# A change to a kernel

A Trainium2 kernel in raw Bass. Each change is traced through the code before it is run; then its result is given, and at the end why.

## The inputs

From the reference program:

~~~python
D_MODEL = 2048
BATCH = 1
SEQ = 256
DEPTH = 1
CHUNK = 64
Q_BLOCK = 128
HEAD_DIM = 128
SB_HEADS = 8
DN_HEADS = 8
SB_WIDTH = SB_HEADS * HEAD_DIM
DN_WIDTH = DN_HEADS * HEAD_DIM
MIX_WIDTH = SB_WIDTH + DN_WIDTH
SHORT_CONV = 4
FFN_CONV = 3
D_FF = 5632
IN_COLS = 3 * SB_WIDTH + 4 * DN_WIDTH + 2 * DN_HEADS
EPS = 1e-6
kernel_name = "sb_gdn_hybrid_convffn_block"
_drawn_inputs = setup_inputs
def setup_inputs(seed: int = 0) -> dict:
    key = jax.random.key(seed)
    ks = jax.random.split(key, 20)
    f32 = jnp.float32
    nrm = lambda k, shape, s: jax.random.normal(k, shape, f32) * s
    gain = lambda k, shape: 1.0 + 0.05 * jax.random.normal(k, shape, f32)
    dt = jnp.exp(jax.random.uniform(ks[5], (DEPTH, DN_HEADS), f32, math.log(1e-3), math.log(1e-1)))
    return {
        "x": jax.random.normal(ks[0], (BATCH, SEQ, D_MODEL), f32),
        "w_in": nrm(ks[1], (DEPTH, D_MODEL, IN_COLS), D_MODEL ** -0.5),
        "sb_out_gain": gain(ks[2], (DEPTH, HEAD_DIM)),
        "dn_conv_w": nrm(ks[3], (DEPTH, SHORT_CONV, 3 * DN_WIDTH), SHORT_CONV ** -0.5),
        "dn_a_log": jnp.log(jax.random.uniform(ks[4], (DEPTH, DN_HEADS), f32, 1.0, 16.0)),
        "dn_dt_bias": dt + jnp.log(-jnp.expm1(-dt)),
        "dn_out_gain": gain(ks[6], (DEPTH, HEAD_DIM)),
        "w_out": nrm(ks[7], (DEPTH, MIX_WIDTH, D_MODEL), MIX_WIDTH ** -0.5),
        "ln_mix_pre": gain(ks[8], (DEPTH, D_MODEL)),
        "ln_mix_post": gain(ks[9], (DEPTH, D_MODEL)),
        "w_up": nrm(ks[10], (DEPTH, D_MODEL, 2 * D_FF), D_MODEL ** -0.5),
        "ffn_conv_w": nrm(ks[11], (DEPTH, FFN_CONV, 2 * D_FF), FFN_CONV ** -0.5),
        "ffn_conv_b": nrm(ks[12], (DEPTH, 2 * D_FF), 0.01),
        "w_down": nrm(ks[13], (DEPTH, D_FF, D_MODEL), D_FF ** -0.5),
        "ln_ffn_pre": gain(ks[14], (DEPTH, D_MODEL)),
        "ln_ffn_post": gain(ks[15], (DEPTH, D_MODEL)),
    }
def setup_inputs(seed=0):
    import zlib
    import numpy as np
    out = dict(_drawn_inputs(seed))
    spreads = {}
    factors = {'dn_out_gain': 2.669, 'ffn_conv_b': 7.09}
    for name, (base, spread) in spreads.items():
        noise = np.random.default_rng([zlib.crc32(name.encode()), seed]).standard_normal(out[name].shape)
        drawn = base * np.exp(spread * noise) if base else spread * noise
        out[name] = __import__('jax').numpy.asarray(drawn.astype(out[name].dtype))
    for name, factor in factors.items():
        out[name] = (out[name] * factor).astype(out[name].dtype)
    return out
~~~

## The kernel

This version passes the check below. Parts that the changes do not touch are left out, as marked.

~~~python
from contextlib import ExitStack
import numpy as np
import concourse.bass as bass
from concourse import mybir
P = 128
T = 256
D = 2048
KT = D // P
DFF = 5632
FT = DFF // P
HEADS = 8
NJ = T // P
EPS = 1e-6
QSCALE = float(P) ** -0.5
# ... lines 15 to 19 left out
RING = 8
AHEAD = 6
BATCHES = 2
BH = HEADS // BATCHES
IN_GROUPS = 14
# ... lines 25 to 32 left out
DOWN_CHUNKS = 2 * HALF_CHUNKS
CHUNKS = IN_CHUNKS + OUT_CHUNKS + UP_CHUNKS + DOWN_CHUNKS
LEVELS = 7
# ... lines 36 to 51 stand in the diff
    f32 = mybir.dt.float32
    f32r = mybir.dt.float32r
    ALU = mybir.AluOpType
    ACT = mybir.ActivationFunctionType
    ctx = ExitStack()
    with ctx:
# ... lines 58 to 66 left out
        ident = sb("ident", [P, P])
        ones = sb("ones", [P, P])
        gains = sb("gains", [P, 4, KT])
        hgains = sb("hgains", [P, 2])
# ... lines 71 to 80 left out
        base = (nc.sbuf_base + 63) // 64 * 64
        xhl = nc.alloc_sbuf_tensor_at("xhl", [P, KT, 2, T], f32r, offset=base)
# ... lines 83 to 86 left out
        arena = nc.alloc_sbuf_tensor_at("arena", [P, room], f32, offset=base)
        act = nc.alloc_sbuf_tensor_at("ffn_act", [P, FT, 2, T], f32r, offset=base)
        used = [0]
        def cut(n):
            a = used[0]
            used[0] += n
            assert used[0] <= room, (used[0], room)
            return arena[:, a:a + n]
        proj = cut(56 * T).rearrange("p (n t) -> p n t", t=T)
        tmat = cut(UNITS * P).rearrange("p (u n) -> p u n", n=P)
        tmatT = cut(UNITS * P).rearrange("p (u n) -> p u n", n=P)
        ltri = cut(UNITS * P).rearrange("p (u n) -> p u n", n=P)
        qa = cut(UNITS * P).rearrange("p (u n) -> p u n", n=P)
        kb = cut(2 * T).rearrange("p (b t) -> p b t", t=T)
        dm = cut(2 * T).rearrange("p (b t) -> p b t", t=T)
        lmask = cut(LEVELS * P).rearrange("p (l n) -> p l n", n=P)
        xb = cut(2 * 4 * P).rearrange("p (b u n) -> p b u n", b=2, n=P)
# ... lines 104 to 109 stand in the diff
        squ = full
        small = xb[0:8, :, :, :].rearrange("p b u n -> p (b u n)").rearrange("p (r t) -> p r t", t=T)
        small2 = bb[0:8, :, :, :].rearrange("p b u n -> p (b u n)").rearrange("p (r t) -> p r t", t=T)
        conv = proj[:, 52:56, :]
        mixo = arena[:, 0:KT * T].rearrange("p (n t) -> p n t", t=T)
# ... lines 115 to 122 left out
        ps = [ctx.enter_context(nc.psum_tensor(f"bank{i}", [P, 512], f32)) for i in range(8)]
# ... lines 124 to 128 left out
        bank_free = sem("bank_free")
# ... lines 130 to 134 left out
        def s(name):
            if name not in T_:
                T_[name] = sem(name)
            return T_[name]
        sums = [0]
        def square_sum(pool, step, src, k, buf, slot):
            if k == 0:
                if sums[0]:
                    pool.wait_ge(s("ss_mm"), sums[0])
                ins = pool.tensor_tensor(ssum[:, :], src[:, k, :], src[:, k, :], ALU.mult)
                sums[0] += 1
            else:
                step(pool.tensor_tensor(buf[:, slot, :], src[:, k, :], src[:, k, :], ALU.mult))
                ins = pool.tensor_tensor(ssum[:, :], ssum[:, :], buf[:, slot, :], ALU.add)
            if k == KT - 1:
# ... lines 150 to 162 stand in the diff
            b, r = divmod(i, 4)
            t0 = 8 * (r // 2) + BH * b + 2 * (r % 2)
            return proj[:, t0:t0 + 2, :]
        def eg(h):
            return tmat[:, h % BH, :]
        def flat(v):
# ... lines 169 to 207 stand in the diff
        @block.sync
        def _(sp):
            for q in range(NX):
# ... lines 211 to 223 left out
        def _(pool):
            n = [0]
            def step(ins):
                n[0] += 1
                ins.then_inc(s("pool_step"), 1)
                pool.wait_ge(s("pool_step"), n[0])
            pool.memset(ones[:, :], 1.0).then_inc(const_ready, 1)
            step(pool.memset(ident[:, :], 0.0))
            pool.affine_select(out=ident[:, :], in_=ident[:, :], compare_op=ALU.not_equal, fill=1.0, base=0,
                               pattern=[[-1, P]], channel_multiplier=1).then_inc(const_ready, 1)
# ... lines 234 to 239 stand in the diff
                m = lmask[:, lv, :].rearrange("p (a b r) -> p a b r", b=2, r=w)
                step(pool.memset(lmask[:, lv, :], 1.0))
                step(pool.affine_select(out=m, in_=m, compare_op=ALU.is_ge, fill=0.0, base=-1,
                                        pattern=[[0, na], [1, 2], [0, w]], channel_multiplier=0))
                step(pool.affine_select(out=m, in_=m, compare_op=ALU.is_ge, fill=0.0, base=0,
                                        pattern=[[-2 * w, na], [0, 2], [0, w]], channel_multiplier=1))
                pool.affine_select(out=m, in_=m, compare_op=ALU.is_ge, fill=0.0, base=w - 1,
                                   pattern=[[2 * w, na], [0, 2], [0, w]], channel_multiplier=-1
# ... lines 248 to 252 left out
            for b in range(BATCHES):
                for i in range(4 * b, 4 * b + 4):
# ... lines 255 to 262 left out
                    pool.tensor_tensor(l2_squares(i).rearrange("p (a t) -> p a t", t=T), l2_pair(i), l2_pair(i),
                                       ALU.mult).then_inc(s("qk_sq"), 1)
                for h in range(BH * b, BH * b + BH):
                    pool.wait_ge(s("dexp"), h + 1)
                    d = dm[:, h % 2, :].rearrange("p (j c) -> p j c", j=2)
                    pool.affine_select(out=d, in_=d, compare_op=ALU.is_ge, fill=0.0, base=0,
                                       pattern=[[0, 2], [1, P]], channel_multiplier=-1).then_inc(s("dmask"), 1)
            pool.wait_ge(bank_free, 4 + 4 * (8 + HEADS // GROUP))
            for h in range(HEADS):
                pool.tensor_scalar(proj[:, 32 + h, :], proj[:, 32 + h, :], QSCALE, 0.0, ALU.mult, ALU.add
                                   ).then_inc(s("sbq"), 1)
            pool.wait_ge(s("dn_done"), 1)
            step(pool.memset(xb[:, 0, 0, :], -1.0))
# ... lines 276 to 294 stand in the diff
            for k in range(KT):
                pool.wait_ge(s("h_tile"), k + 1)
                square_sum(pool, step, res, k, squ[:, 0:2, :], k % 2)
# ... lines 298 to 303 left out
            with pool.Fori(0, UP_STEPS) as i:
                for q in range(GROUP):
                    pool.wait_ge(s("act_hi"), i * 4 + (q + 1))
                    pool.tensor_tensor(act[:, bass.ds(i * 4 + q, 1), 1, :].rearrange("p a t -> p (a t)"),
                                       prod[:, q % 2, :],
                                       act[:, bass.ds(i * 4 + q, 1), 0, :].rearrange("p a t -> p (a t)").bitcast(f32),
                                       ALU.subtract).then_inc(s("act_lo"), 1)
# ... lines 311 to 314 left out
        def _(act_e):
# ... lines 316 to 353 left out
            def follow(place):
                while at[0] < place:
                    at[0] += 1
                    p = at[0]
                    g, r = divmod(p, 16)
                    if p < 16 * IN_GROUPS:
                        split(g, AHEAD + r)
                    if (p - 13) % 16 < GROUP and 13 <= p < 16 * IN_GROUPS + 1:
                        group_halves((p - 13) // 16, (p - 13) % 16)
                    if r == 10 and 1 <= g <= 8:
                        t0 = GROUP_TILE[g - 1]
                        if g % 4:
                            act_e.wait_ge(s("conv_done"), 4 * (g - 1 - (g - 1) // 4) + 4)
                            src = conv[:, :, :]
                        else:
                            act_e.wait_ge(bank_free, 4 * g + 4)
                            src = proj[:, t0:t0 + 4, :]
                        nc.scalar.activation(proj[:, t0:t0 + 4, :], src, ACT.Silu).then_inc(s("silu_done"), 1)
            follow(0)
            n = [0]
            def step(ins):
                n[0] += 1
                ins.then_inc(s("act_step"), 1)
                act_e.wait_ge(s("act_step"), n[0])
            act_e.wait_ge(s("ba_done"), 1)
            nc.scalar.activation(small[:, 0, :], ps[4][0:8, 0:T], ACT.Exp, scale=-1.0).then_inc(s("eb"), 1)
# ... lines 380 to 382 left out
            nc.scalar.activation(gate[:, 2:3], gate[:, 0:1], ACT.Exp).then_inc(s("ga"), 1)
            nc.scalar.activation(small2[:, 0, :], small[:, 3, :], ACT.Ln, bias=1.0).then_inc(s("ga"), 1)
            follow(4)
            act_e.wait_ge(s("gc_ready"), 2)
            nc.scalar.activation(small2[:, 1, :], rows[:, 1, :], ACT.Exp).then_inc(s("eg_row"), 1)
            nc.scalar.activation(rows[:, 3, 0:P], rows[:, 1, 0:P], ACT.Exp, scale=-1.0, bias=rows[:, 1, P - 1:P]
# ... lines 389 to 399 stand in the diff
                    nc.scalar.activation(dm[:, h % 2, :], dm[:, h % 2, :], ACT.Exp).then_inc(s("dexp"), 1)
                    nc.scalar.activation(eg(h), ps[4 + h % 2][:, T + P:2 * T], ACT.Exp).then_inc(s("eg_ready"), 1)
                for i in range(2 * LEVELS * b, 2 * LEVELS * (b + 1)):
                    follow(PLACE["x", i] + 1)
# ... lines 404 to 406 left out
                    nc.scalar.activation(xb[:, i % 2, :, :], ps[4][:, :] if i % 2 == 0 else ps[5][:, :], ACT.Copy
                                         ).then_inc(s("x_sb"), 1)
                follow(PLACE["w", b] + 1)
                act_e.wait_ge(s("w_mm"), b + 1)
                nc.scalar.activation(neg_w, ps[5][:, :], ACT.Copy, scale=-1.0).then_inc(s("w_sb"), 1)
# ... lines 412 to 460 stand in the diff
                act_e.wait_ge(s(inv), 1)
                nc.scalar.activation(rstd[:, :], vrow[:, :], ACT.Sqrt).then_inc(s(rs), 1)
            for k in range(KT):
                act_e.wait_ge(s("hn_f"), k + 1)
                nc.scalar.activation(xhl[:, k, 0, :], full[:, k, :], ACT.Copy).then_inc(s("hn_hi"), 1)
# ... lines 466 to 471 left out
            def act_hi(i, q):
                act_e.wait_ge(s("prod_ready"), i * 4 + (q + 5))
                nc.scalar.activation(act[:, bass.ds(i * 4 + q, 1), 0, :].rearrange("p a t -> p (a t)"),
                                     prod[:, q % 2, :], ACT.Copy).then_inc(s("act_hi"), 1)
# ... lines 476 to 515 left out
        def _(dve):
            V = nc.vector
            n = [0]
            def step(ins):
                n[0] += 1
                ins.then_inc(s("dve_step"), 1)
                dve.wait_ge(s("dve_step"), n[0])
# ... lines 523 to 562 left out
            def follow(place):
                while at[0] < place:
                    at[0] += 1
                    p = at[0]
                    g, r = divmod(p, 16)
                    if p < 16 * IN_GROUPS:
                        split(g, AHEAD + r)
                    if (p - 13) % 16 < GROUP and 13 <= p < 16 * IN_GROUPS + 1:
                        g_, j = divmod(p - 13, 16)
                        if g_ == IN_GROUPS - 1 and j == 0:
                            dve.wait_ge(s("silu_done"), 8)
                        added(4 * g_ + j, j, j, proj[:, GROUP_TILE[g_] + j, :])
                    if r in (1, 3, 5, 7) and 1 <= g <= 7 and g != 4:
                        conv_tile(g - 1, r // 2)
# ... lines 577 to 584 left out
            for j in range(NJ):
                V.tensor_tensor_scan(rows[:, 1, j * P:(j + 1) * P], small[:, 2, 0:P], small[:, 1, j * P:(j + 1) * P],
                                     0.0, ALU.mult, ALU.add).then_inc(s("gc_ready"), 1)
            dve.wait_ge(s("eg_row"), 1)
            V.tensor_tensor(rows[:, 2, :], rows[:, 0, :], small2[:, 1, :], ALU.mult).then_inc(s("bg_row"), 1)
            follow(11)
# ... lines 591 to 606 stand in the diff
                    follow(PLACE["bc", h] + 1)
                    dve.wait_ge(s("bc_mm"), h + 1)
# ... lines 609 to 612 left out
                    for j in range(NJ):
                        ins = V.tensor_scalar(dm[:, b, j * P:(j + 1) * P], ps[4 + b][:, T + j * P:T + (j + 1) * P],
                                              cols[:, j, h:h + 1], 0.0, ALU.subtract, ALU.min)
                    ins.then_inc(s("ddiff"), 1)
# ... lines 617 to 651 left out
                for i in range(i0, i0 + 2 * LEVELS):
# ... lines 653 to 655 left out
                    for t_, bank in ((tmat, 6), (tmatT, 7)):
# ... lines 657 to 659 left out
                        ins = V.tensor_tensor(v, v, ps[bank][:, :], ALU.subtract)
                    ins.then_inc(s("t_ready"), 1)
                    if i + 3 < i0 + 2 * LEVELS:
                        level_b(i + 3)
                follow(PLACE["u", batch] + 1)
                dve.wait_ge(s("u_mm"), batch + 1)
                V.tensor_copy(v_new[0], ps[4][:, :]).then_inc(s("v0_sb"), 1)
# ... lines 667 to 701 stand in the diff
                for j in range(GROUP):
                    if j:
                        split(g, AHEAD + 12 + j)
                    dve.wait_ge(half_ready, g * 4 + (j + 1))
                    V.tensor_tensor(mixo[:, bass.ds(g * 4 + (j - 4 * IN_GROUPS), 1), :].rearrange("p a t -> p (a t)"),
                                    ps[j][:, 0:T], halfs[j % 4], ALU.add).then_inc(bank_free, 1)
                    dve.wait_ge(bank_free, g * 4 + (j + 5))
                    V.memset(mark[:, 0:1], 0.0).then_inc(s("mixo_tile"), 1)
            def inverse(idx, name, bank):
                dve.wait_ge(s("ss_mm"), idx)
                step(V.tensor_scalar(vrow[:, :], ps[bank][:, 0:T], 1.0 / D, EPS, ALU.mult, ALU.add))
                V.reciprocal(vrow[:, :], vrow[:, :]).then_inc(s(name), 1)
# ... lines 714 to 800 left out
        def _(pe):
# ... lines 802 to 824 left out
            for k in range(KT):
                last = M(ps[5][0:8, 0:T], wba[:, k, 8:16], full[:, k, :], start=(k == 0), stop=(k == KT - 1))
# ... lines 827 to 829 left out
            def follow(place):
                while at[0] < min(place, 16 * IN_GROUPS):
                    g, r = divmod(at[0], 16)
                    at[0] += 1
                    tile_piece(g, r)
            def x_mm(i):
# ... lines 836 to 841 left out
                    pe.wait_ge(s("x_sb"), i - 1)
                for u in range(4):
# ... lines 844 to 849 stand in the diff
            for n_, (r, j) in enumerate(((1, 0), (1, 1), (0, 0), (0, 1), (2, 1), (3, 0))):
# ... lines 851 to 868 stand in the diff
                    follow(PLACE["bc", h])
                    pe.wait_ge(s("l2_done"), 4 * b_ + 4)
# ... lines 871 to 873 left out
                    M(ps[4 + b][:, :], sel[:, h, :], rows[:, 0:2, :].rearrange("p r t -> p (r t)"),
                      start=True, stop=True).then_inc(s("bc_mm"), 1)
                    follow(PLACE["a", h])
                    pe.wait_ge(s("kb_ready"), h + 1)
# ... lines 878 to 884 stand in the diff
                        last = M(ps[6 + b][:, j * T + P:(j + 1) * T], proj[:, 8 + h, cs], proj[:, h, cs],
                                 start=True, stop=True)
                    last.then_inc(s("a_mm"), 1)
                    follow(PLACE["tok", h])
                    pe.wait_ge(s("qd_ready"), h + 1)
                    pe.wait_ge(s("silu_done"), 4 * b_ + 3)
                    for x_, t_ in ((0, 16 + h), (1, 8 + h)):
                        for j in range(NJ):
                            last = nc.tensor.transpose(ps[6 + b][:, (2 * x_ + j) * P:(2 * x_ + j + 1) * P],
                                                       proj[:, t_, j * P:(j + 1) * P], ident[:, :])
                    last.then_inc(s("tok_mm"), 1)
                follow(PLACE["x", i0])
                pe.wait_ge(s("t_init"), b_ + 1)
                pe.wait_ge(s("tok_sb"), BH * (b_ + 1))
# ... lines 899 to 921 left out
                for i, h in enumerate(heads):
                    c = slice(i * P, (i + 1) * P)
                    last = M(ps[5][:, c], proj[:, 8 + h, P:T], tmatT[:, 2 * i + 1, :], start=True, stop=True)
                last.then_inc(s("w_mm"), 1)
                follow(PLACE["s", b_])
                pe.wait_ge(s("v0_sb"), b_ + 1)
                for i, h in enumerate(heads):
                    c = slice(i * P, (i + 1) * P)
                    last = M(ps[6][:, c], proj[:, 8 + h, 0:P], v_new[0][:, c], start=True, stop=True)
                last.then_inc(s("s_mm"), 1)
                follow(PLACE["v1", b_])
                pe.wait_ge(s("w_sb"), b_ + 1)
                pe.wait_ge(s("s_sb"), b_ + 1)
                for i, h in enumerate(heads):
                    c = slice(i * P, (i + 1) * P)
                    M(ps[7][:, c], tmatT[:, 2 * i + 1, :], proj[:, 16 + h, P:T], start=True, stop=False)
                    last = M(ps[7][:, c], neg_w[:, c], state[:, c], start=False, stop=True)
                last.then_inc(s("v1_mm"), 1)
                follow(PLACE["o", BH * b_])
                pe.wait_ge(s("v1_sb"), b_ + 1)
                for i, h in enumerate(heads):
# ... lines 943 to 1000 stand in the diff
                pe.wait_ge(s("ss_ready"), i + 1)
                M(ps[4][:, 0:T], ones[:, :], ssum[:, :], start=True, stop=True
# ... lines 1003 to 1009 left out
            def down_chunk(c, k, slot, first, lastc, hf):
                for j in range(DOWN_TILES):
# ... lines 1012 to 1014 left out
                    if first and (hf or j < 4):
                        pe.wait_ge(bank_free, (DC + j + 1) if hf == 0 else (DC + j + 5))
# ... lines 1017 to 1081 left out
~~~

## The check

Each version is built for the chip and then run in the instruction-level simulator with its race detector on. The run must end, and the outputs must be finite and agree with the reference within bounds. A version can fail by a data race, a semaphore race, a deadlock, NaN or inf, wrong values, a read of memory that it has not written, or a refusal by the build. The simulator fills memory that was never written with NaN and refuses most reads of bytes that still belong to an earlier tile. The race detector takes semaphore waits and drains, with what follows from them, as order. Queue order serves between TensorE's matmuls and transposes, except in the row-tile case below; on another engine it does not order a compute instruction's write after an earlier compute instruction's read, whatever the distance. It also counts as data races, when nothing orders them, two engines on one PSUM bank and 32-partition quadrant, reads included; two matmuls from different row tiles of one tiling mode into one bank and quadrant; and two Pool instructions in which different Q7 cores both read or both write the same 16 partitions, the cores being counted from each operand's start partition. A wait on an engine's compute instruction covers its earlier compute instructions. Most reads of SBUF or PSUM bytes last written under another tensor's name are refused, padding included.

## Change 1, to the kernel above

~~~diff
--- before.py
+++ after.py
@@ -36,16 +36,20 @@
 UNITS = BH * NJ
 GROUP_TILE = [8 * r + BH * b for b in range(BATCHES) for r in range(4)] + [32 + 4 * g for g in range(6)]
 PLACE = {}
-for _b, (_l2, _hd, _inv, _rec) in enumerate(((46, 56, 75, 113), (134, 143, 162, 200))):
+for _b, _l2 in enumerate((50, 131)):
+    _hd, _inv, _rec = _l2 + 9, _l2 + 23, _l2 + 57
     for _i in range(4):
-        PLACE["l2", 4 * _b + _i] = _l2 + 2 * _i
-        for _n, _name in enumerate(("bc", "a", "tok")):
-            PLACE[_name, BH * _b + _i] = _hd + 4 * _i + 2 * _n
+        PLACE["l2", 4 * _b + _i] = _l2 + _i
+        PLACE["l2b", 4 * _b + _i] = _l2 + 5 + _i
+        for _n, _name in ((0, "bc"), (2, "a"), (3, "tok")):
+            PLACE[_name, BH * _b + _i] = _hd + 3 * _i + _n
         PLACE["o", BH * _b + _i] = _rec + 9 + 2 * _i
-        PLACE["norm", BH * _b + _i] = _rec + 12 + 2 * _i
+        PLACE["norm", BH * _b + _i] = _rec + 11 + 2 * _i
+    for _i in range(2):
+        PLACE["normb", 2 * _b + _i] = _rec + 20 + 2 * _i
     for _i in range(2 * LEVELS):
-        PLACE["x", 2 * LEVELS * _b + _i] = _inv + 5 * _i // 2
-        PLACE["y", 2 * LEVELS * _b + _i] = _inv + 5 * _i // 2 + 4
+        PLACE["x", 2 * LEVELS * _b + _i] = _inv + 9 * _i // 4
+        PLACE["y", 2 * LEVELS * _b + _i] = _inv + 9 * _i // 4 + 3
     for _name, _n in (("u", 0), ("w", 1), ("s", 3), ("v1", 6)):
         PLACE[_name, _b] = _rec + _n
 def hybrid_block_kernel(nc, x, wts, w_ba, norm_gains, head_gains, dn_conv, dn_gate, ffn_cw, ffn_cb, out):
@@ -104,6 +108,8 @@
         bb = cut(2 * 4 * P).rearrange("p (b u n) -> p b u n", b=2, n=P)
         rows = cut(4 * T)[0:8, :].rearrange("p (r t) -> p r t", t=T)
         sel = cut(4 * T)[0:8, :].rearrange("p (h m) -> p h m", m=P)
+        nrow = cut(T)[0:8, :]
+        esel = cut(8 * 8).rearrange("p (h m) -> p h m", m=8)
         osb = cut(4 * T).rearrange("p (b n) -> p b n", n=T)
         a0 = 56 * T
         full = arena[:, a0:a0 + KT * T].rearrange("p (k t) -> p k t", t=T)
@@ -150,13 +156,11 @@
                 ins.then_inc(s("ss_ready"), 1)
             else:
                 step(ins)
-        spb = arena[:, a0:a0 + 8 * 512].rearrange("p (b n) -> p b n", n=512)
-        AB = [spb[:, i, 0:384] for i in (0, 1)]
-        SP = [spb[:, i, 0:384] for i in (2, 3)]
-        AT = [spb[:, i, 0:384] for i in (4, 5)]
-        VT = [spb[:, i, 0:256] for i in (6, 7)]
-        def l2b(i):
-            return ltri[:, 4 * (i % 2):4 * (i % 2) + 4, :].rearrange("p u n -> p (u n)")
+        spb = arena[:, a0:a0 + 4 * 1024].rearrange("p (b n) -> p b n", n=1024)
+        SP = [spb[:, i, 0:384] for i in range(4)]
+        AT = [spb[:, i, 384:768] for i in range(4)]
+        VT = [spb[:, i, 768:1024] for i in range(4)]
+        ZB = [ps[4], ps[5], ps[6], ps[3]]
         def l2_squares(i):
             return qa[:, 4 * (i % 2):4 * (i % 2) + 4, :].rearrange("p u n -> p (u n)")
         def l2_pair(i):
@@ -169,39 +173,8 @@
             return v.rearrange("p u n -> p (u n)")
         neg_w, state = flat(tmat[:, 0:4, :]), flat(tmat[:, 4:8, :])
         v_new = [flat(ltri[:, 0:4, :]), flat(ltri[:, 4:8, :])]
-        def l2_apply(dve, i):
-            dve.wait_ge(s("l2_rstd"), i + 1)
-            nc.vector.tensor_tensor(l2_pair(i), l2_pair(i), l2b(i).rearrange("p (a t) -> p a t", t=T), ALU.mult
-                                    ).then_inc(s("l2_done"), 1)
-        def head_norm_inv(dve, h, name, bank):
-            dve.wait_ge(s(f"{name}_mm"), h + 1)
-            b = osb[:, 2 + h % 2, :]
-            nc.vector.tensor_scalar(b, ps[bank + h % 2][:, 0:T] if name == "on" else ps[4 + h % 2][:, 0:T],
-                                    1.0 / P, EPS, ALU.mult, ALU.add).then_inc(s(f"{name}_v"), 1)
-            dve.wait_ge(s(f"{name}_v"), h + 1)
-            nc.vector.reciprocal(b, b).then_inc(s(f"{name}_inv"), 1)
-        def dn_gate_out(dve, h):
-            V = nc.vector
-            dve.wait_ge(s("on_rstd"), h + 1)
-            V.scalar_tensor_tensor(proj[:, h, :], proj[:, h, :], hgains[:, 1:2], osb[:, 2 + h % 2, :],
-                                   ALU.mult, ALU.mult).then_inc(s("mixd_n"), 1)
-            dve.wait_ge(s("mixd_n"), h + 1)
-            V.tensor_tensor(proj[:, h, :], proj[:, h, :], proj[:, 24 + h, :], ALU.mult).then_inc(s("mixd_f"), 1)
-        def sb_out(dve, h):
-            V = nc.vector
-            dve.wait_ge(s("son_rstd"), h + 1)
-            V.scalar_tensor_tensor(proj[:, 32 + h, :], proj[:, 32 + h, :], hgains[:, 0:1], osb[:, 2 + h % 2, :],
-                                   ALU.mult, ALU.mult).then_inc(s("mixs_f"), 1)
-            dve.wait_ge(s("mixs_hi"), h + 1)
-            V.tensor_tensor(xhl[:, h, 1, :], proj[:, 32 + h, :], xhl[:, h, 0, :].bitcast(f32), ALU.subtract
-                            ).then_inc(s("mix_lo"), 1)
-        def norm_mm(pe, h, follow):
-            follow(PLACE["norm", h])
-            pe.wait_ge(s("o_sq"), h + 1)
-            if h >= 2:
-                pe.wait_ge(s("on_v"), h - 1)
-            nc.tensor.matmul(ps[6 + h % 2][:, 0:T], ones[:, :], osb[:, h % 2, :], start=True, stop=True
-                             ).then_inc(s("on_mm"), 1)
+        def flat_t(v):
+            return v.rearrange("p n t -> p (n t)")
         block = ctx.enter_context(nc.Block())
         x_v = x
         NX = 4
@@ -234,6 +207,9 @@
             step(pool.memset(sel[:, :, :], 1.0))
             pool.affine_select(out=sel[:, :, :], in_=sel[:, :, :], compare_op=ALU.is_equal, fill=0.0, base=0,
                                pattern=[[-1, HEADS], [0, P]], channel_multiplier=1).then_inc(s("sel_ready"), 1)
+            step(pool.memset(esel[:, :, :], 1.0))
+            pool.affine_select(out=esel[:, :, :], in_=esel[:, :, :], compare_op=ALU.is_equal, fill=0.0, base=0,
+                               pattern=[[-1, 8], [1, 8]], channel_multiplier=0).then_inc(s("sel_ready"), 1)
             for lv in range(LEVELS):
                 w = 1 << lv
                 na = P // (2 * w)
@@ -276,19 +252,21 @@
             pool.memset(xb[:, 0, 1, :], -1.0).then_inc(s("tri_ready"), 1)
             pool.affine_select(out=xb[:, 0, 0, :], in_=xb[:, 0, 0, :], compare_op=ALU.is_ge, fill=0.0, base=0,
                                pattern=[[-1, P]], channel_multiplier=1).then_inc(s("tri_ready"), 1)
-            for h in range(HEADS):
-                pool.wait_ge(s("sp_ready"), h + 1)
-                for lot in (0, 2 * P):
-                    v = SP[h % 2][:, lot:lot + P]
-                    ins = pool.affine_select(out=v, in_=v, compare_op=ALU.is_ge, fill=0.0, base=-1,
-                                             pattern=[[1, P]], channel_multiplier=-1)
-                ins.then_inc(s("sp_mask"), 1)
-                pool.wait_ge(s("att_exp"), h + 1)
-                for lot in (0, 2 * P):
-                    v = AT[h % 2][:, lot:lot + P]
-                    ins = pool.affine_select(out=v, in_=v, compare_op=ALU.is_ge, fill=0.0, base=-1,
-                                             pattern=[[1, P]], channel_multiplier=-1)
-                ins.then_inc(s("att_mask"), 1)
+            for t in range(HEADS + 2):
+                if t < HEADS:
+                    pool.wait_ge(s("sp_ready"), t + 1)
+                    for lot in (0, 2 * P):
+                        v = SP[t % 4][:, lot:lot + P]
+                        ins = pool.affine_select(out=v, in_=v, compare_op=ALU.is_ge, fill=0.0, base=-1,
+                                                 pattern=[[1, P]], channel_multiplier=-1)
+                    ins.then_inc(s("sp_mask"), 1)
+                if t >= 2:
+                    pool.wait_ge(s("att_exp"), t - 1)
+                    for lot in (0, 2 * P):
+                        v = AT[(t - 2) % 4][:, lot:lot + P]
+                        ins = pool.affine_select(out=v, in_=v, compare_op=ALU.is_ge, fill=0.0, base=-1,
+                                                 pattern=[[1, P]], channel_multiplier=-1)
+                    ins.then_inc(s("att_mask"), 1)
             for k in range(KT):
                 pool.wait_ge(s("mixo_tile"), k + 1)
                 square_sum(pool, step, mixo, k, squ[:, 0:2, :], k % 2)
@@ -389,11 +367,9 @@
                                  ).then_inc(s("ke_row"), 1)
             for b in range(BATCHES):
                 heads = range(BH * b, BH * b + BH)
-                for i in range(4 * b, 4 * b + 4):
-                    follow(PLACE["l2", i] + 1)
-                    act_e.wait_ge(s("l2_inv"), i + 1)
-                    nc.scalar.activation(l2b(i), l2b(i), ACT.Sqrt, scale=(QSCALE * QSCALE if i % 4 < 2 else 1.0)
-                                         ).then_inc(s("l2_rstd"), 1)
+                follow(PLACE["l2", 4 * b + 3] + 2)
+                act_e.wait_ge(s("l2_inv"), b + 1)
+                nc.scalar.activation(nrow, nrow, ACT.Sqrt).then_inc(s("l2_rstd"), 1)
                 for h in heads:
                     follow(PLACE["bc", h] + 1)
                     act_e.wait_ge(s("ddiff"), h + 1)
@@ -412,49 +388,46 @@
                 follow(PLACE["s", b] + 1)
                 act_e.wait_ge(s("s_mm"), b + 1)
                 nc.scalar.activation(state, ps[6][:, :], ACT.Copy).then_inc(s("s_sb"), 1)
-                for h in list(heads) + [None]:
-                    if h is not None:
-                        follow(PLACE["o", h] + 1)
-                        act_e.wait_ge(s("o_mm"), h + 1)
-                        nc.scalar.activation(proj[:, h, :], ps[4 + h % 2][:, 0:T], ACT.Copy).then_inc(s("o_sb"), 1)
-                        if h >= 2:
-                            act_e.wait_ge(s("on_mm"), h - 1)
-                        nc.scalar.activation(osb[:, h % 2, :], ps[4 + h % 2][:, 0:T], ACT.Square).then_inc(s("o_sq"), 1)
                 for h in heads:
-                    follow(PLACE["norm", h] + 1)
-                    act_e.wait_ge(s("on_inv"), h + 1)
-                    nc.scalar.activation(osb[:, 2 + h % 2, :], osb[:, 2 + h % 2, :], ACT.Sqrt).then_inc(s("on_rstd"), 1)
+                    follow(PLACE["o", h] + 1)
+                    act_e.wait_ge(s("o_mm"), h + 1)
+                    if h >= 4:
+                        act_e.wait_ge(s("on_mm"), h - 3)
+                    nc.scalar.activation(osb[:, h % 4, :], ps[4 + h % 2][:, 0:T], ACT.Square).then_inc(s("o_sq"), 1)
+                    nc.scalar.activation(proj[:, h, :], ps[4 + h % 2][:, 0:T], ACT.Copy).then_inc(s("o_sb"), 1)
+                follow(PLACE["norm", BH * b + 3] + 2)
+                act_e.wait_ge(s("on_inv"), b + 1)
+                nc.scalar.activation(nrow, nrow, ACT.Sqrt).then_inc(s("on_rstd"), 1)
             follow(16 * IN_GROUPS + 1)
-            act_e.wait_ge(s("mixd_f"), HEADS)
+            act_e.wait_ge(s("mixd_f"), HEADS // 2)
             act_e.wait_ge(piece_used, 4 * IN_CHUNKS + RING)
             nc.scalar.activation(xhl[:, HEADS:2 * HEADS, 0, :], proj[:, 0:HEADS, :], ACT.Copy).then_inc(s("mixd_hi"), 1)
-            for h in range(HEADS + 1):
-                if h < HEADS:
-                    act_e.wait_ge(s("z_mm"), h + 1)
-                    if h >= 2:
-                        act_e.wait_ge(s("sp_ready"), h - 1)
-                    step(nc.scalar.activation(AB[h % 2], ps[4 + h % 2][:, 0:384], ACT.Abs))
-                    step(nc.scalar.activation(AB[h % 2], AB[h % 2], ACT.Exp, scale=-1.0))
-                    nc.scalar.activation(AB[h % 2], AB[h % 2], ACT.Ln, bias=1.0).then_inc(s("ln_ready"), 1)
-                if h >= 1:
-                    g = h - 1
+            for t in range(HEADS + 3):
+                if t < HEADS:
+                    act_e.wait_ge(s("z_mm"), t + 1)
+                    if t >= 4:
+                        act_e.wait_ge(s("c_mm"), t - 3)
+                    step(nc.scalar.activation(SP[t % 4], ZB[t % 4][:, 0:384], ACT.Abs))
+                    step(nc.scalar.activation(SP[t % 4], SP[t % 4], ACT.Exp, scale=-1.0))
+                    nc.scalar.activation(SP[t % 4], SP[t % 4], ACT.Ln, bias=1.0).then_inc(s("ln_ready"), 1)
+                if 2 <= t < HEADS + 2:
+                    g = t - 2
                     act_e.wait_ge(s("c_mm"), g + 1)
-                    if g >= 2:
-                        act_e.wait_ge(s("av_mm"), g - 1)
-                    nc.scalar.activation(AT[g % 2], ps[4 + g % 2][:, 0:384], ACT.Exp).then_inc(s("att_exp"), 1)
-            for h in range(HEADS + 1):
-                if h < HEADS:
-                    act_e.wait_ge(s("so_sb"), h + 1)
-                    if h >= 2:
-                        act_e.wait_ge(s("son_mm"), h - 1)
-                    nc.scalar.activation(osb[:, h % 2, :], proj[:, 32 + h, :], ACT.Square).then_inc(s("so_sq"), 1)
-                if h:
-                    g = h - 1
-                    act_e.wait_ge(s("son_inv"), g + 1)
-                    nc.scalar.activation(osb[:, 2 + g % 2, :], osb[:, 2 + g % 2, :], ACT.Sqrt
-                                         ).then_inc(s("son_rstd"), 1)
-                    act_e.wait_ge(s("mixs_f"), g + 1)
-                    nc.scalar.activation(xhl[:, g, 0, :], proj[:, 32 + g, :], ACT.Copy).then_inc(s("mixs_hi"), 1)
+                    if g >= 4:
+                        act_e.wait_ge(s("av_mm"), g - 3)
+                    nc.scalar.activation(AT[g % 4], ZB[g % 4][:, 0:384], ACT.Exp).then_inc(s("att_exp"), 1)
+                if t >= 3:
+                    g = t - 3
+                    act_e.wait_ge(s("so_sb"), g + 1)
+                    if g >= 4:
+                        act_e.wait_ge(s("son_mm"), g - 3)
+                    nc.scalar.activation(osb[:, g % 4, :], proj[:, 32 + g, :], ACT.Square).then_inc(s("so_sq"), 1)
+            act_e.wait_ge(s("son_inv"), 1)
+            nc.scalar.activation(nrow, nrow, ACT.Sqrt).then_inc(s("son_rstd"), 1)
+            for i in range(HEADS // 2):
+                act_e.wait_ge(s("mixs_f"), i + 1)
+                nc.scalar.activation(xhl[:, 2 * i:2 * i + 2, 0, :], proj[:, 32 + 2 * i:34 + 2 * i, :], ACT.Copy
+                                     ).then_inc(s("mixs_hi"), 1)
             with act_e.Fori(IN_GROUPS, IN_GROUPS + OUT_GROUPS) as g:
                 slots(g, 0, 17)
             for stage, (inv, rs) in enumerate((("m_inv", "m_rstd"), ("h_inv", "h_rstd"))):
@@ -591,16 +564,16 @@
             dve.wait_ge(s("cols_mm"), 1)
             V.tensor_copy(cols[:, :, :].rearrange("p r h -> p (r h)"), ps[6][:, 0:48]).then_inc(s("cols_sb"), 1)
             for batch in range(BATCHES):
+                follow(PLACE["l2", 4 * batch + 3] + 1)
+                dve.wait_ge(s("l2_mm"), 4 * batch + 4)
+                step(V.tensor_scalar(nrow, ps[4][0:8, 0:T], EPS, None, ALU.add))
+                V.reciprocal(nrow, nrow).then_inc(s("l2_inv"), 1)
                 for i in range(4 * batch, 4 * batch + 4):
-                    follow(PLACE["l2", i] + 1)
-                    dve.wait_ge(s("l2_mm"), i + 1)
-                    if i >= 2:
-                        dve.wait_ge(s("l2_done"), i - 1)
-                    step(V.tensor_scalar(l2b(i), ps[4 + i % 2][:, :], EPS, None, ALU.add))
-                    V.reciprocal(l2b(i), l2b(i)).then_inc(s("l2_inv"), 1)
-                    if i % 4:
-                        l2_apply(dve, i - 1)
-                l2_apply(dve, 4 * batch + 3)
+                    follow(PLACE["l2b", i] + 1)
+                    dve.wait_ge(s("l2_bc"), i + 1)
+                    V.scalar_tensor_tensor(l2_pair(i), l2_pair(i), QSCALE if i % 4 < 2 else 1.0,
+                                           ps[4 + i % 2][:, :].rearrange("p (a t) -> p a t", t=T), ALU.mult, ALU.mult
+                                           ).then_inc(s("l2_done"), 1)
                 for h in range(BH * batch, BH * batch + BH):
                     b = h % 2
                     u = 2 * (h % BH)
@@ -667,35 +640,51 @@
                 follow(PLACE["v1", batch] + 1)
                 dve.wait_ge(s("v1_mm"), batch + 1)
                 V.tensor_copy(v_new[1], ps[7][:, :]).then_inc(s("v1_sb"), 1)
-                for h in range(BH * batch, BH * batch + BH):
-                    follow(PLACE["norm", h] + 1)
-                    head_norm_inv(dve, h, "on", 6)
-                    if h % BH:
-                        dn_gate_out(dve, h - 1)
-                dn_gate_out(dve, BH * batch + BH - 1)
+                follow(PLACE["norm", BH * batch + BH - 1] + 1)
+                dve.wait_ge(s("on_mm"), BH * (batch + 1))
+                step(V.tensor_scalar(nrow, ps[6][0:8, 0:T], 1.0 / P, EPS, ALU.mult, ALU.add))
+                V.reciprocal(nrow, nrow).then_inc(s("on_inv"), 1)
+                for i in range(2 * batch, 2 * batch + 2):
+                    follow(PLACE["normb", i] + 1)
+                    dve.wait_ge(s("on_bc"), i + 1)
+                    dve.wait_ge(s("o_sb"), 2 * i + 2)
+                    o = flat_t(proj[:, 2 * i:2 * i + 2, :])
+                    V.scalar_tensor_tensor(o, o, hgains[:, 1:2], ps[6 + i % 2][:, :], ALU.mult, ALU.mult
+                                           ).then_inc(s("mixd_n"), 1)
+                    dve.wait_ge(s("mixd_n"), i + 1)
+                    V.tensor_tensor(o, o, flat_t(proj[:, 24 + 2 * i:26 + 2 * i, :]), ALU.mult).then_inc(s("mixd_f"), 1)
             follow(16 * IN_GROUPS + 1)
             V.memset(mark[:, 0:1], 0.0).then_inc(s("dn_done"), 1)
             dve.wait_ge(s("mixd_hi"), 1)
             V.tensor_tensor(xhl[:, HEADS:2 * HEADS, 1, :], proj[:, 0:HEADS, :],
                             xhl[:, HEADS:2 * HEADS, 0, :].bitcast(f32), ALU.subtract).then_inc(s("mix_lo"), 1)
-            for h in range(HEADS + 1):
-                if h < HEADS:
-                    b = h % 2
-                    dve.wait_ge(s("ln_ready"), h + 1)
-                    if h >= 2:
-                        dve.wait_ge(s("c_mm"), h - 1)
-                    V.scalar_tensor_tensor(SP[b], ps[4 + b][:, 0:384], 0.0, AB[b], ALU.max, ALU.add
+            for t in range(HEADS + 3):
+                if t < HEADS:
+                    dve.wait_ge(s("vt_mm"), t + 1)
+                    if t >= 4:
+                        dve.wait_ge(s("av_mm"), t - 3)
+                    V.tensor_copy(VT[t % 4], ps[7][:, 0:T]).then_inc(s("vt_sb"), 1)
+                    dve.wait_ge(s("ln_ready"), t + 1)
+                    V.scalar_tensor_tensor(SP[t % 4], ZB[t % 4][:, 0:384], 0.0, SP[t % 4], ALU.max, ALU.add
                                            ).then_inc(s("sp_ready"), 1)
-                    dve.wait_ge(s("vt_mm"), h + 1)
-                    V.tensor_copy(VT[b], ps[6][:, 0:T]).then_inc(s("vt_sb"), 1)
-                if h:
-                    dve.wait_ge(s("av_mm"), h)
-                    V.tensor_copy(proj[:, 32 + h - 1, :], ps[7][:, 0:T]).then_inc(s("so_sb"), 1)
-            for h in range(HEADS):
-                head_norm_inv(dve, h, "son", 6)
-                if h:
-                    sb_out(dve, h - 1)
-            sb_out(dve, HEADS - 1)
+                if t >= 3:
+                    g = t - 3
+                    dve.wait_ge(s("av_mm"), g + 1)
+                    V.tensor_copy(proj[:, 32 + g, :], ps[g % 2][:, 0:T]).then_inc(s("so_sb"), 1)
+            dve.wait_ge(s("son_mm"), HEADS)
+            step(V.tensor_scalar(nrow, ps[2][0:8, 0:T], 1.0 / P, EPS, ALU.mult, ALU.add))
+            V.reciprocal(nrow, nrow).then_inc(s("son_inv"), 1)
+            for i in range(HEADS // 2 + 1):
+                if i < HEADS // 2:
+                    dve.wait_ge(s("son_bc"), i + 1)
+                    dve.wait_ge(s("so_sb"), HEADS)
+                    o = flat_t(proj[:, 32 + 2 * i:34 + 2 * i, :])
+                    V.scalar_tensor_tensor(o, o, hgains[:, 0:1], ps[4 + i][:, :], ALU.mult, ALU.mult
+                                           ).then_inc(s("mixs_f"), 1)
+                if i:
+                    dve.wait_ge(s("mixs_hi"), i)
+                    V.tensor_tensor(xhl[:, 2 * i - 2:2 * i, 1, :], proj[:, 30 + 2 * i:32 + 2 * i, :],
+                                    xhl[:, 2 * i - 2:2 * i, 0, :].bitcast(f32), ALU.subtract).then_inc(s("mix_lo"), 1)
             with dve.Fori(IN_GROUPS, IN_GROUPS + OUT_GROUPS) as g:
                 for r in range(13):
                     split(g, AHEAD + r)
@@ -844,6 +833,11 @@
                     last = M(ps[4 + g][:, u * P:(u + 1) * P], bb[:, g, u, :], tmat[:, 4 * g + u, :],
                              start=True, stop=True)
                 last.then_inc(s("x_mm"), 1)
+            def norm_mm(h):
+                follow(PLACE["norm", h])
+                pe.wait_ge(s("o_sq"), h + 1)
+                M(ps[6][0:8, 0:T], esel[:, h, :], osb[:, h % 4, :], start=(h % BH == 0), stop=(h % BH == BH - 1)
+                  ).then_inc(s("on_mm"), 1)
             follow(10)
             pe.wait_ge(s("bg_row"), 1)
             pe.wait_ge(s("ke_row"), 1)
@@ -851,18 +845,28 @@
                 last = nc.tensor.transpose(ps[6][:, 8 * n_:8 * n_ + 8], rows[:, r, j * P:(j + 1) * P], ident[0:8, 0:8])
             last.then_inc(s("cols_mm"), 1)
             pe.wait_ge(s("ga"), 2)
-            pe.wait_ge(s("sel_ready"), 1)
+            pe.wait_ge(s("sel_ready"), 2)
             for b_ in range(BATCHES):
                 heads = range(BH * b_, BH * b_ + BH)
                 i0 = 2 * LEVELS * b_
                 for i in range(4 * b_, 4 * b_ + 4):
                     follow(PLACE["l2", i])
                     pe.wait_ge(s("qk_sq"), i + 1)
-                    if i >= 2:
-                        pe.wait_ge(s("l2_inv"), i - 1)
                     if b_:
-                        pe.wait_ge(s("o_sq"), BH)
-                    M(ps[4 + i % 2][:, :], ones[:, :], l2_squares(i), start=True, stop=True).then_inc(s("l2_mm"), 1)
+                        pe.wait_ge(s("o_sb"), BH)
+                    for a in range(2):
+                        last = M(ps[4][0:8, 0:T], esel[:, 2 * (i % 4) + a, :], l2_squares(i)[:, a * T:(a + 1) * T],
+                                 start=(i % 4 == 0 and a == 0), stop=(i % 4 == 3 and a == 1))
+                    last.then_inc(s("l2_mm"), 1)
+                for i in range(4 * b_, 4 * b_ + 4):
+                    follow(PLACE["l2b", i])
+                    pe.wait_ge(s("l2_rstd"), b_ + 1)
+                    if i % 4 >= 2:
+                        pe.wait_ge(s("l2_done"), i - 1)
+                    for a in range(2):
+                        last = M(ps[4 + i % 2][:, a * T:(a + 1) * T], sel[:, 2 * (i % 4) + a, :], nrow,
+                                 start=True, stop=True)
+                    last.then_inc(s("l2_bc"), 1)
                 pe.wait_ge(s("cols_sb"), 1)
                 for h in heads:
                     b = h % 2
@@ -878,7 +882,7 @@
                     if h >= 2:
                         pe.wait_ge(s("tok_sb"), h - 1)
                     if b_:
-                        pe.wait_ge(s("on_v"), BH)
+                        pe.wait_ge(s("mixd_n"), BH // 2)
                     for j in range(NJ):
                         cs = slice(j * P, (j + 1) * P)
                         M(ps[6 + b][:, j * T:j * T + P], proj[:, 8 + h, cs], kb[:, b, cs], start=True, stop=True)
@@ -943,58 +947,72 @@
                     c = slice(i * P, (i + 1) * P)
                     follow(PLACE["o", h])
                     if i >= 2:
-                        pe.wait_ge(s("o_sq"), h - 1)
+                        pe.wait_ge(s("o_sb"), h - 1)
                     bank = ps[4 + h % 2]
                     M(bank[:, 0:P], v_new[0][:, c], qa[:, 2 * i, :], start=True, stop=True)
                     M(bank[:, P:T], state[:, c], proj[:, h, P:T], start=True, stop=False)
                     M(bank[:, P:T], v_new[1][:, c], qa[:, 2 * i + 1, :], start=False, stop=True
                       ).then_inc(s("o_mm"), 1)
                     if i:
-                        norm_mm(pe, h - 1, follow)
-                norm_mm(pe, BH * b_ + BH - 1, follow)
+                        norm_mm(h - 1)
+                norm_mm(BH * b_ + BH - 1)
+                for i in range(2 * b_, 2 * b_ + 2):
+                    follow(PLACE["normb", i])
+                    pe.wait_ge(s("on_rstd"), b_ + 1)
+                    for a in range(2):
+                        last = M(ps[6 + i % 2][:, a * T:(a + 1) * T], sel[:, 2 * i + a, :], nrow, start=True, stop=True)
+                    last.then_inc(s("on_bc"), 1)
             follow(16 * IN_GROUPS)
             pe.wait_ge(s("x_sb"), 4 * LEVELS)
             pe.wait_ge(s("sbq"), HEADS)
             pe.wait_ge(s("dn_done"), 1)
             pe.wait_ge(s("tri_ready"), 2)
-            for h in range(HEADS + 1):
-                if h < HEADS:
-                    b = h % 2
-                    if h >= 2:
-                        pe.wait_ge(s("att_exp"), h - 1)
-                    M(ps[4 + b][:, 0:T], proj[:, 40 + h, 0:P], proj[:, 32 + h, :], start=True, stop=False,
+            pe.wait_ge(bank_free, 4 * IN_GROUPS + 4)
+            for t in range(HEADS + 4):
+                if t < HEADS:
+                    zb = ZB[t % 4]
+                    if t >= 4:
+                        pe.wait_ge(s("att_exp"), t - 3)
+                    M(zb[:, 0:T], proj[:, 40 + t, 0:P], proj[:, 32 + t, :], start=True, stop=False,
                       skip_group_check=True)
-                    M(ps[4 + b][:, T:T + P], proj[:, 40 + h, P:T], proj[:, 32 + h, P:T], start=False, stop=True,
+                    M(zb[:, T:T + P], proj[:, 40 + t, P:T], proj[:, 32 + t, P:T], start=False, stop=True,
                       skip_group_check=True).then_inc(s("z_mm"), 1)
-                    if h:
-                        pe.wait_ge(s("vt_sb"), h)
+                    if t:
+                        pe.wait_ge(s("vt_sb"), t)
                     for j in range(NJ):
-                        last = nc.tensor.transpose(ps[6][:, j * P:(j + 1) * P], proj[:, 48 + h, j * P:(j + 1) * P],
-                                                   ident[:, :])
+                        last = nc.tensor.transpose(ps[7][:, j * P:(j + 1) * P],
+                                                   proj[:, 48 + t, j * P:(j + 1) * P], ident[:, :])
                     last.then_inc(s("vt_mm"), 1)
-                if h:
-                    g = h - 1
-                    b = g % 2
+                if 2 <= t < HEADS + 2:
+                    g = t - 2
+                    zb = ZB[g % 4]
                     pe.wait_ge(s("sp_mask"), g + 1)
                     tri, neg1 = xb[:, 0, 0, :], xb[:, 0, 1, :]
-                    M(ps[4 + b][:, 0:T], tri, SP[b][:, 0:T], start=False, stop=False, skip_group_check=True)
-                    M(ps[4 + b][:, P:T], neg1, SP[b][:, T:T + P], start=False, stop=False, skip_group_check=True)
-                    M(ps[4 + b][:, T:T + P], tri, SP[b][:, T:T + P], start=False, stop=True, skip_group_check=True
+                    M(zb[:, 0:T], tri, SP[g % 4][:, 0:T], start=False, stop=False, skip_group_check=True)
+                    M(zb[:, P:T], neg1, SP[g % 4][:, T:T + P], start=False, stop=False, skip_group_check=True)
+                    M(zb[:, T:T + P], tri, SP[g % 4][:, T:T + P], start=False, stop=True, skip_group_check=True
                       ).then_inc(s("c_mm"), 1)
+                if 3 <= t < HEADS + 3:
+                    g = t - 3
                     pe.wait_ge(s("att_mask"), g + 1)
                     pe.wait_ge(s("vt_sb"), g + 1)
-                    if g:
-                        pe.wait_ge(s("so_sb"), g)
-                    M(ps[7][:, 0:P], VT[b][:, 0:P], AT[b][:, 0:P], start=True, stop=True)
-                    M(ps[7][:, P:T], VT[b][:, 0:P], AT[b][:, P:T], start=True, stop=False)
-                    M(ps[7][:, P:T], VT[b][:, P:T], AT[b][:, T:T + P], start=False, stop=True
-                      ).then_inc(s("av_mm"), 1)
-            for h in range(HEADS):
-                pe.wait_ge(s("so_sq"), h + 1)
-                if h >= 2:
-                    pe.wait_ge(s("son_v"), h - 1)
-                M(ps[4 + h % 2][:, 0:T], ones[:, :], osb[:, h % 2, :], start=True, stop=True).then_inc(s("son_mm"), 1)
-            pe.wait_ge(s("mix_lo"), HEADS + 1)
+                    if g >= 2:
+                        pe.wait_ge(s("so_sb"), g - 1)
+                    ob, v, at_ = ps[g % 2], VT[g % 4], AT[g % 4]
+                    M(ob[:, 0:P], v[:, 0:P], at_[:, 0:P], start=True, stop=True)
+                    M(ob[:, P:T], v[:, 0:P], at_[:, P:T], start=True, stop=False)
+                    M(ob[:, P:T], v[:, P:T], at_[:, T:T + P], start=False, stop=True).then_inc(s("av_mm"), 1)
+                if t >= 4:
+                    g = t - 4
+                    pe.wait_ge(s("so_sq"), g + 1)
+                    M(ps[2][0:8, 0:T], esel[:, g, :], osb[:, g % 4, :], start=(g == 0), stop=(g == HEADS - 1)
+                      ).then_inc(s("son_mm"), 1)
+            for i in range(HEADS // 2):
+                pe.wait_ge(s("son_rstd"), 1)
+                for a in range(2):
+                    last = M(ps[4 + i][:, a * T:(a + 1) * T], sel[:, 2 * i + a, :], nrow, start=True, stop=True)
+                last.then_inc(s("son_bc"), 1)
+            pe.wait_ge(s("mix_lo"), HEADS // 2 + 1)
             with pe.Fori(IN_GROUPS, IN_GROUPS + OUT_GROUPS) as g:
                 group(g)
             for i in range(2):
~~~

### Trace

1. The diff, in order.
   - PLACE: new positions. Batch 0 has l2 50..53, l2b 55..58, bc 59+3i, x from 73, rec 107, o 116..122, norm 118..124, normb 127 and 129. Batch 1 is all of this plus 81.
   - Arena: `nrow` [8,256] and `esel` [128,8,8] are added.
   - spb becomes 4 slots of 1024 (SP, AT, VT). AB and l2b are removed. ZB is banks 4, 5, 6, 3.
   - Old norm helpers are removed; `flat_t` is added.
   - Pool: esel is built and sel_ready reaches 2; the mask loop is skewed by 2.
   - ACT: one Sqrt per batch on nrow; o_sq now precedes o_sb; four-slot attention; pair copies to xhl.
   - DVE: batched inverse, broadcast read from PSUM, pair outputs.
   - PE: one-hot column sums into `ps[4]`, `ps[6]` and `ps[2]` rows 0:8; sel broadcasts; attention skewed to t-4; mix_lo waited at 5.

2. Space. Growth is 256+64 floats, 1280 bytes. Floats used: 14336 + 4096 + 512 + 512 + 896 + 1024 + 1024 + 1024 + 1024 + 320 + 1024 = 25792. `room` stands in omitted lines, so the assert cannot be totalled. `full` spans a0 to a0+4096 floats (tmat to qa), and spb is the same 4096; neither reaches nrow or esel.

3. Is esel right? The affine value is -h+m and equality keeps the 1, so column h is ones on all partitions. With K=128 and M=8, `esel[:, h, :]` adds the head's sum to row h and 0 to the others. The memset is stepped before the select, and PE waits `sel_ready` 2. On GpSimd each core handles its own 16 partitions.

4. L2 sums. PE, i=0..3, a=0,1: rows 0..7 of `ps[4][0:8]`, start only at the first and stop only at the last. Could another `first_mm` clear the open group? It would clear the whole bank in quadrant 0 (the Trainium skill's PSUM page). The in-projection groups use `ps[0..3]`, and nothing printed writes bank 4 between places 50 and 53. Batch 1 waits `o_sb` 4, now the later of ACT's two reads of banks 4/5, so both reads are covered.

5. L2 apply. DVE writes nrow (stepped), takes the reciprocal (l2_inv b+1), ACT does Sqrt (l2_rstd b+1), and PE broadcasts rows 2(i%4)+a. PE i=0 overwrites bank 4, whose DVE read finished before l2_rstd. i=2 waits l2_done 1, i=3 waits 2, i=6 waits 5: the matching bank's reader each time. The factor is QSCALE for i%4<2 and 1.0 otherwise; formerly it was Sqrt of QSCALE² times the inverse, the same value. bc on 4/5 waits l2_done 4b+4.

6. Places: can the engines block each other? PE reaches 53 and issues the last l2_mm. DVE needs p=54, ACT p=55, and PE asks for l2_rstd at 55. DVE conv_tile(2) runs at 49, 51, 53, 55; the last is inside `follow(56)`, before l2_bc 1 is awaited. ACT's silu for group 2 is at p=58, reached in `follow(60)`, and PE wants silu 3 only at 62. At norm: PE issues norm_mm(3) at 124, DVE follows to 125, ACT to 126 (group_halves of group 7 at 125 and 126), and PE waits on_rstd at 127 with pieces 0..126 issued. DVE's p=128 comes before its on_bc wait; PE gives on_bc at 127 and goes on to issue piece 127 with no further wait on DVE at 128 printed. No cycle. The x/y order is x0 73, x1 75, y0 76, x2 77: the same interleave as before.

7. Output norm, DeltaNet. `osb[:, h%4]`: h=4 waits on_mm 1, h=7 waits 4. on_mm accumulates in `ps[6][0:8]`; its first write waits o_sq, later on ACT than s_sb, the last read of bank 6. Batch 1 leaves rows 0..3 at 0, giving 1/EPS=1e6 and root 1e3: finite and never selected. on_bc i=2,3 selects rows 4..7. Bank 7's v1 read precedes on_inv on DVE. The stt waits `o_sb` 2i+2, and ACT's silu of tiles 24.. precedes that in ACT's stream. The removed on_v wait on `a` becomes `mixd_n` 2, which covers both reads of 6 and 7. ACT asks mixd_f 4, and 2 per batch gives 4.

8. nrow reuse. The "on" write follows DVE's own l2_bc waits. The batch 1 l2 write follows on_bc 2. The "son" write follows on_bc 4. Each proves that PE's reads are over, and through rstd that ACT's are.

9. Attention banks. PE z(t) for t=4 waits att_exp 1, t=7 waits 4. Is bank 3 free at t=3? `bank_free` 60 proves all 14 groups added, and that also frees `ps[0..2]`. Banks 6 and 7 were last read before dn_done. Per bank: ACT Abs, then DVE after ln_ready, PE c after sp_mask, ACT Exp after c_mm. No two overlap. Bank 7: each transpose pair waits vt_sb t.

10. Slots. SP[t%4]: ACT waits c_mm t-3. VT: DVE waits av_mm t-3. AT: ACT waits av_mm g-3. Each names the head four earlier. ps[g%2]: g=2 waits so_sb 1, g=7 waits 6. SP in place of AB: Abs and Exp are stepped, Ln is followed by ln_ready before DVE's in-place write, and Pool masks after sp_ready.

11. Loop trips. At t=4, PE needs att_exp(0) (ACT trip 2, c_mm(0) from PE trip 2), vt_sb(3) (early in DVE trip 3), sp_mask(2), att_mask(1) (Pool trip 3), and so_sq(0) (ACT trip 3, after so_sb(0) in DVE trip 3, after av(0) in PE trip 3). All are earlier. Last trips: Pool t=9 masks head 7; ACT and DVE t=10 serve head 7; PE t=11 sums head 7. No wait is short.

12. son. Bank 2 rows 0:8: start at g=0, stop at g=7, no other writer. son_bc goes to 4, 5, 6, 7: PE has waited vt_sb 8, and son_rstd follows all ACT exps. Both halves set start; the second clears bits, not data. DVE waits so_sb 8 before reading its own copies. mixs_f and mixs_hi are 4 each, mix_lo is 1+4=5, and PE asks 5. Pair slices 30+2i..32+2i match xhl 2i-2..2i. The output groups reuse 0..3 only after mix_lo, behind every reader.

13. Legality. scalar_tensor_tensor has one PSUM tensor and one SBUF tensor; M=8 and K=8 start at partition 0; each output is at most one bank. Pool touches only SBUF. The omitted Pool waits before the squares cannot be judged.

14. Weighing: no fault is found. The riskiest new access is z in bank 3, closed by `pe.wait_ge(bank_free, 4 * IN_GROUPS + 4)`. What remains is in omitted lines (room, Pool's waits for qa). The forecast is a pass.

Verdict before the run: it passes the check (chance of passing: 80 in 100).

### Result

The version passed the check.

## Why change 1 passed

A near version failed with a data race:

~~~text
PsumBankConflict: PSUM bank conflict (core 0): DVE READ(bank7) and the earlier PE WRITE(bank7) both use PSUM bank 7, partitions 0-31, and nothing orders them: the earlier instruction is PE instruction #2343 and engine DVE is only synchronized with PE instructions through #2339.
Prior Instruction I-7815 :  PE Matmult out=[dt.float32@bank7_set+384:[[512, 128], [1, 128]]] in=[dt.float32@ident_set:[[128, 128], [1, 128]], dt.float32@arena_52_set+12672:[[26510, 128], [1, 128]]] start_tensor_calc=True stop_tensor_calc=True is_transpose=True tile_size=(128, 128) tile_position=(0, 0)  update:S[vt_mm]++1
[cut]
~~~

From that version to this one:

~~~diff
--- before.py
+++ after.py
@@ -419,8 +419,8 @@
                 if t >= 3:
                     g = t - 3
-                    act_e.wait_ge(s("av_mm"), g + 1)
+                    act_e.wait_ge(s("so_sb"), g + 1)
                     if g >= 4:
                         act_e.wait_ge(s("son_mm"), g - 3)
-                    nc.scalar.activation(osb[:, g % 4, :], ps[g % 2][:, 0:T], ACT.Square).then_inc(s("so_sq"), 1)
+                    nc.scalar.activation(osb[:, g % 4, :], proj[:, 32 + g, :], ACT.Square).then_inc(s("so_sq"), 1)
             act_e.wait_ge(s("son_inv"), 1)
             nc.scalar.activation(nrow, nrow, ACT.Sqrt).then_inc(s("son_rstd"), 1)
@@ -664,5 +664,5 @@
                     if t >= 4:
                         dve.wait_ge(s("av_mm"), t - 3)
-                    V.tensor_copy(VT[t % 4], ps[7][:, t % 2 * T:(t % 2 + 1) * T]).then_inc(s("vt_sb"), 1)
+                    V.tensor_copy(VT[t % 4], ps[7][:, 0:T]).then_inc(s("vt_sb"), 1)
                     dve.wait_ge(s("ln_ready"), t + 1)
                     V.scalar_tensor_tensor(SP[t % 4], ZB[t % 4][:, 0:384], 0.0, SP[t % 4], ALU.max, ALU.add
@@ -978,8 +978,8 @@
                     M(zb[:, T:T + P], proj[:, 40 + t, P:T], proj[:, 32 + t, P:T], start=False, stop=True,
                       skip_group_check=True).then_inc(s("z_mm"), 1)
-                    if t >= 2:
-                        pe.wait_ge(s("vt_sb"), t - 1)
+                    if t:
+                        pe.wait_ge(s("vt_sb"), t)
                     for j in range(NJ):
-                        last = nc.tensor.transpose(ps[7][:, t % 2 * T + j * P:t % 2 * T + (j + 1) * P],
+                        last = nc.tensor.transpose(ps[7][:, j * P:(j + 1) * P],
                                                    proj[:, 48 + t, j * P:(j + 1) * P], ident[:, :])
                     last.then_inc(s("vt_mm"), 1)
@@ -999,5 +999,4 @@
                     if g >= 2:
                         pe.wait_ge(s("so_sb"), g - 1)
-                        pe.wait_ge(s("so_sq"), g - 1)
                     ob, v, at_ = ps[g % 2], VT[g % 4], AT[g % 4]
                     M(ob[:, 0:P], v[:, 0:P], at_[:, 0:P], start=True, stop=True)
~~~

It holds because bank 7 has one user at a time in the attention loop. PE transposes head t's values into `ps[7]`, and DVE copies them out to `VT[t % 4]`. PE fills the bank again only behind `if t:` / `pe.wait_ge(s("vt_sb"), t)`, which proves that copy t-1 has finished. DVE in turn reads only after `vt_mm` t+1.

The near version gave alternate heads alternate 256-column halves and waited only `vt_sb` t-1, from t=2. Head t+1's transposes could then write one half while DVE read the other. The message names a transpose with `update:S[vt_mm]++1` at bank 7 column 384. That is the odd half, j=1, so t is odd, and its input at arena offset 12672 = 49 * 256 + 128 is `proj` tile 48+1, so t is 1. DVE was synchronized only through PE #2339, not #2343. That is four PE instructions back: two z matmuls and two transposes, so #2339 is head 0's last transpose. The cut message does not print the DVE instruction, but a read of bank 7 synchronized only that far is the `VT` copy of head 0.

The same diff makes a second change that this message does not report. In the near version ACT's Square read `ps[g % 2]` behind `av_mm` g+1, the same count behind which DVE copied that bank out, so nothing printed orders the two reads. The passing version lets ACT read the SBUF copy behind `so_sb` g+1, which leaves DVE the only reader of that bank and makes PE's `so_sq` wait unnecessary there.

The deciding rule is in the check's text and the Trainium skill's PSUM page: collisions go by bank and 32-partition quadrant, so disjoint columns give no protection. The page reports a hardware error with wrong read data on trn2 for such overlaps. This near version's effect on a chip was not run.

The trace in hindsight. Step 9 decided it: "Bank 7: each transpose pair waits vt_sb t" is the line that excludes the reported race. Its words fit t=1 to 7; at t=0 the `if t:` skips the wait, and the `dn_done` wait named in the same step covers that. Recounted and right: 25792 floats in step 2, the places in step 6, `bank_free` 60 in step 9, and `mix_lo` 5 in step 12. 

Step 2 left the total open against the unprinted `room`, and step 13 left open Pool's waits before the squares. The pass settles both for the check. The near message's arena row of 26510 elements also exceeds 25792.

To carry over. When a PSUM bank is split into halves so that one engine fills one while another drains the other, check that a wait orders every access to the whole bank and quadrant, since disjoint columns still collide.
